# A change to a kernel

A Trainium2 kernel in Tile. Each change is traced through the code before it is run; then its result is given, and at the end why.

## The inputs

From the reference program:

~~~python
D_MODEL = 2048
BATCH = 1
SEQ = 512
DEPTH = 1
D_MIX = D_MODEL
D_CONV = D_MIX // 2
CONV_WIDTH = 3
N_HEADS = 8
HEAD_DIM = 128
D_ATTN = N_HEADS * HEAD_DIM
N_KV_HEADS = 2
GQA_GROUP = N_HEADS // N_KV_HEADS
D_KV = N_KV_HEADS * HEAD_DIM
N_BRANCH = 3
CMP_LEN = 32
CMP_STRIDE = 16
CMP_HIDDEN = 256
SLC_LEN = 64
N_SLC = 16
WINDOW = 512
Q_BLOCK = 128
ROPE_THETA = 10000.0
D_FF = 4 * D_MODEL
EPS = 1e-6
FORCE_BONUS = 1e4
D_IN = 3 * D_CONV + D_ATTN + 2 * N_BRANCH * D_KV + N_BRANCH * N_HEADS
kernel_name = "hybrid_shortconv_nsa_adaln_block"
_drawn_inputs = setup_inputs
def setup_inputs(seed: int = 0) -> dict:
    key = jax.random.key(seed)
    ks = jax.random.split(key, 24)
    f32 = jnp.float32
    def nrm(k, shape, s):
        return jax.random.normal(k, shape, f32) * s
    L = DEPTH
    return {
        "x": nrm(ks[0], (BATCH, SEQ, D_MODEL), 1.0),
        "c": nrm(ks[1], (BATCH, D_MODEL), 1.0),
        "w_ada": nrm(ks[2], (L, D_MODEL, 6 * D_MODEL), 0.5 * D_MODEL ** -0.5),
        "b_ada": nrm(ks[3], (L, 6 * D_MODEL), 0.02),
        "norm1_g": 1.0 + nrm(ks[4], (L, D_MODEL), 0.02),
        "w_in": nrm(ks[5], (L, D_MODEL, D_IN), D_MODEL ** -0.5),
        "conv_w": nrm(ks[6], (L, CONV_WIDTH, D_CONV), CONV_WIDTH ** -0.5),
        "conv_b": nrm(ks[7], (L, D_CONV), 0.02),
        "cmp_pe_k": nrm(ks[8], (L, CMP_LEN, HEAD_DIM), 0.1),
        "cmp_pe_v": nrm(ks[9], (L, CMP_LEN, HEAD_DIM), 0.1),
        "cmp_w1_k": nrm(ks[10], (L, CMP_LEN * HEAD_DIM, CMP_HIDDEN), (CMP_LEN * HEAD_DIM) ** -0.5),
        "cmp_w2_k": nrm(ks[11], (L, CMP_HIDDEN, HEAD_DIM), CMP_HIDDEN ** -0.5),
        "cmp_w1_v": nrm(ks[12], (L, CMP_LEN * HEAD_DIM, CMP_HIDDEN), (CMP_LEN * HEAD_DIM) ** -0.5),
        "cmp_w2_v": nrm(ks[13], (L, CMP_HIDDEN, HEAD_DIM), CMP_HIDDEN ** -0.5),
        "gnorm_conv_g": 1.0 + nrm(ks[14], (L, D_CONV), 0.02),
        "gnorm_attn_g": 1.0 + nrm(ks[15], (L, D_ATTN), 0.02),
        "w_out": nrm(ks[16], (L, D_MIX, D_MODEL), D_MIX ** -0.5),
        "norm2_g": 1.0 + nrm(ks[17], (L, D_MODEL), 0.02),
        "w_ff1": nrm(ks[18], (L, D_MODEL, D_FF), D_MODEL ** -0.5),
        "w_ff2": nrm(ks[19], (L, D_FF, D_MODEL), D_FF ** -0.5),
        "normf_g": 1.0 + nrm(ks[20], (D_MODEL,), 0.02),
    }
def setup_inputs(seed=0):
    import zlib
    import numpy as np
    out = dict(_drawn_inputs(seed))
    spreads = {}
    factors = {'norm1_g': 7.133,
     'conv_b': 191.53,
     'cmp_pe_k': 8.0,
     'cmp_pe_v': 13.234,
     'gnorm_conv_g': 112.316,
     'gnorm_attn_g': 109.901,
     'norm2_g': 18.091,
     'normf_g': 24.011}
    for name, (base, spread) in spreads.items():
        noise = np.random.default_rng([zlib.crc32(name.encode()), seed]).standard_normal(out[name].shape)
        drawn = base * np.exp(spread * noise) if base else spread * noise
        out[name] = __import__('jax').numpy.asarray(drawn.astype(out[name].dtype))
    for name, factor in factors.items():
        out[name] = (out[name] * factor).astype(out[name].dtype)
    return out
~~~

## The kernel

This version passes the check below. Parts that the changes do not touch are left out, as marked.

~~~python
import math
from contextlib import ExitStack
import concourse.bass as bass
import concourse.tile as tile
from concourse import mybir
from concourse._compat import with_exitstack
F32 = mybir.dt.float32
F32R = mybir.dt.float32r
BF16 = mybir.dt.bfloat16
AF = mybir.ActivationFunctionType
OP = mybir.AluOpType
AX = mybir.AxisListType
P = 128
T = 512
D = 2048
NK = D // P
HD = 128
NG = 2
NR = 4
NQ = T // P
NCMP = (T - 32) // 16 + 1
EPS = 1e-6
NEG = -1e30
SCALE = HD ** -0.5
BLOB = 1072
SLOT = 1032
NMAIN = 29
NSIDE = 7
# ... lines 29 to 32 left out
C_COS, C_SIN, C_ID, C_MASK, C_CMASK, C_ROW, C_END = 0, 512, 1024, 1152, 1280, 1408, 1409
M_SH1, M_SC1, M_G1, M_SH2, M_SC2, M_G2 = range(6)
class LazyWeights:
    def __init__(self, make, src, first):
        self.make, self.src, self.first, self.got = make, src, first, {}
    def __getitem__(self, i):
        if i not in self.got:
            self.got[i] = self.make(self.src[self.first + i])
        return self.got[i]
@with_exitstack
def hybrid_layer(ctx: ExitStack, tc: tile.TileContext, a, out):
    nc = tc.nc
    PSUM = bass.MemoryType.PSUM
    consts = ctx.enter_context(tc.tile_pool(name="consts", bufs=1))
    small = ctx.enter_context(tc.tile_pool(name="small", bufs=4))
    stage = ctx.enter_context(tc.tile_pool(name="stage", bufs=2))
    mainp = ctx.enter_context(tc.tile_pool(name="mainp", bufs=NMAIN))
    def slot(dtype=F32, name="m"):
        return mainp.tile([P, SLOT], dtype, name=name, tag="m")
    def pair(dtype=F32, name="m"):
        return slot(dtype, name)[:, :2 * T].rearrange("p (a b) -> p a b", a=2)
    def temp(shape=(P, T), dtype=F32, name="t"):
        return small.tile(list(shape), dtype, name=name, tag="t", bufs=5)
    def accum(name="sacc"):
        return small.tile([P, T], F32, name=name, tag="acc2k", bufs=2)
    def load(src, cols=1024):
        raw = stage.tile([P, BLOB], F32, name="raw", bufs=3)
        nc.sync.dma_start(out=raw[:, :cols], in_=src)
        return raw
    def weights(src, cols=1024, spare=False):
        raw = load(src, cols)
        if spare:
            wh, wl = slot(F32R, name="swh"), slot(F32R, name="swl")
        else:
            wh = stage.tile([P, BLOB], F32R, name="wh")
            wl = stage.tile([P, BLOB], F32R, name="wl")
        nc.scalar.activation(wh[:, :cols], raw[:, :cols], AF.Copy)
        nc.vector.tensor_tensor(out=wl[:, :cols], in0=raw[:, :cols], in1=wh[:, :cols].bitcast(F32),
                                op=OP.subtract)
        return wh, wl
    def split(dst, src):
        nc.scalar.activation(dst[:, 0], src, AF.Copy)
        nc.vector.tensor_tensor(out=dst[:, 1], in0=src, in1=dst[:, 0].bitcast(F32), op=OP.subtract)
    def mm3(ps, lh, ll, rh, rl, start, stop):
        nc.tensor.matmul(ps, lh, rh, start=start, stop=False)
        nc.tensor.matmul(ps, lh, rl, start=False, stop=False)
        nc.tensor.matmul(ps, ll, rh, start=False, stop=stop)
    cs = [pair(name="cs") for _ in range(2)]
    for i in range(2):
        src = a["c"][:, i * 1024:(i + 1) * 1024]
        nc.sync.dma_start(out=cs[i].rearrange("p a b -> p (a b)"),
                          in_=bass.AP(tensor=src.tensor, offset=src.offset, ap=[[0, P], [1, 1024]]))
    vec = consts.tile([P, V_END], F32, name="vec")
    nc.sync.dma_start(out=vec, in_=a["vec"][:, :V_END])
    xs = []
    for i in range(NK // 2):
        x2 = pair(name="x2")
        nc.sync.dma_start(out=x2, in_=a["xt"][i])
        xs.append(x2)
    cst = consts.tile([P, C_END - C_ID], F32, name="cst")
    nc.sync.dma_start(out=cst, in_=a["cst"][:, C_ID:])
    ident = cst[:, :P]
    cmask = cst[:, C_CMASK - C_ID:C_ROW - C_ID].rearrange("p (b n) -> p b n", b=NQ)
    rowv = cst[:, C_ROW - C_ID:]
    ident_r = consts.tile([P, P], F32R, name="ident_r")
    mask_r = consts.tile([P, P], F32R, name="mask_r")
    rot = pair(name="rot")
    cos, sin = rot[:, 0], rot[:, 1]
    ones = consts.tile([P, P], F32, name="ones")
    nc.vector.memset(ones, 1.0)
    eps = consts.tile([P, 1], F32, name="eps")
    nc.vector.memset(eps, EPS)
    mod = consts.tile([P, 96], F32, name="mod")
    aff = consts.tile([P, 2 * NK], F32, name="aff")
# ... lines 107 to 111 left out
    nc.scalar.activation(small.tile([P, 1], F32, name="junk"), eps, AF.Sqrt)
    def ada(n, early=False):
        acc = small.tile([P, 2], F32, name="acc")
# ... lines 115 to 124 left out
        nc.vector.scalar_tensor_tensor(out=mod[:, n:n + 1], in0=acc[:, 0:1], scalar=acc[:, 1:2],
                                       in1=vec[:, V_BADA + n:V_BADA + n + 1], op0=OP.add, op1=OP.add)
    def col(which, k):
        return mod[:, which * NK + k:which * NK + k + 1]
    def row_norm(bank, square, width, dst, t0=0, t1=NQ):
        total = bank()
        for t in range(t0, t1):
            nc.tensor.matmul(total[:, t:t + 1], square[:, t * P:(t + 1) * P], ones[:, 0:1],
                             start=True, stop=True)
        row_bcast(bank, total[:, t0:t1], width, dst[:, t0 * P:t1 * P])
    def row_bcast(bank, total, width, dst):
        n = total.shape[-1]
        rs = small.tile([P, NQ], F32, name="rs")[:, :n]
        nc.scalar.activation(rs, total, AF.Sqrt, scale=1.0 / width, bias=eps)
        nc.vector.reciprocal(rs, rs)
        dg = temp([P, NQ, P], name="dg")[:, :n]
        nc.vector.tensor_tensor(out=dg, in0=ident[:, None, :].to_broadcast([P, n, P]),
                                in1=rs[:, :, None].to_broadcast([P, n, P]), op=OP.mult)
        ps = bank()
        nc.tensor.matmul(ps[:, :n * P], ones, dg.rearrange("p a b -> p (a b)"), start=True, stop=True)
        nc.scalar.activation(dst, ps[:, :n * P], AF.Copy)
    def modulated(dst, x, k, which, sh):
        t = temp(name="tmod")[:, :x.shape[-1]]
        nc.scalar.activation(t, x, AF.Identity, scale=aff[:, which * NK + k:which * NK + k + 1],
                             bias=col(sh, k))
        split(dst, t)
    def scale_col(which, k, sc, g):
        nc.vector.scalar_tensor_tensor(out=aff[:, which * NK + k:which * NK + k + 1], in0=col(sc, k),
                                       scalar=1.0, in1=vec[:, g + k:g + k + 1], op0=OP.add, op1=OP.mult)
    proj = ExitStack()
    side = proj.enter_context(tc.tile_pool(name="side", bufs=NSIDE, reuse_waits="tile"))
    psp = proj.enter_context(tc.tile_pool(name="psp", bufs=8, space=PSUM))
    def bank():
        return psp.tile([P, T], F32, name="ps")
# ... lines 159 to 167 left out
    row_norm(bank, sx[:, 0], D, rb)
    def outer(ps, k, src, first, last, per=8, cut=0):
        wh, wl = weights(src)
        for n in range(per):
            s = slice((cut * per + n) * P, (cut * per + n + 1) * P)
            mm3(ps[n], wh[:, s], wl[:, s], hs[k][:, 0], hs[k][:, 1], first, last)
# ... lines 174 to 176 left out
    todo += [M_G1 * NK + k for k in range(NK)] + [w * NK + k for k in range(NK) for w in (M_SC2, M_SH2)] \
        + [M_G2 * NK + k for k in range(NK)]
    def more_ada(n, early=True):
        for _ in range(min(n, len(todo))):
            ada(todo.pop(0), early)
    for half in range(2):
        for grp in range(2):
            ps = [bank() for _ in range(8)]
            for k in range(8 * half, 8 * half + 8):
                if grp == 0:
# ... lines 187 to 194 left out
                    h = side.tile([P, 2, T], F32R, name="h") if k < NSIDE else pair(F32R, name="h_m")
# ... lines 196 to 200 left out
            for n in range(8):
                if half == 0:
                    if n % 2 == 0:
                        pp = pair(name="part")
                    part[grp, n] = pp[:, n % 2]
                    nc.scalar.activation(part[grp, n], ps[n], AF.Copy)
                else:
                    nc.vector.tensor_tensor(out=part[grp, n], in0=ps[n], in1=part[grp, n], op=OP.add)
        if half == 0:
            nc.scalar.activation(ident_r, ident, AF.Copy)
            nc.scalar.activation(mask_r, cst[:, C_MASK - C_ID:C_CMASK - C_ID], AF.Copy)
            nc.sync.dma_start(out=rot, in_=a["cst"][:, C_COS:C_ID].rearrange("p (a b) -> p a b", a=2))
    def rope(dst, ps):
        t = pair(name="rt")
        nc.vector.tensor_tensor(out=t[:, 0], in0=ps, in1=cos, op=OP.mult)
        nc.vector.tensor_tensor(out=t[0:64, 1], in0=ps[64:128], in1=sin[64:128], op=OP.mult)
        nc.vector.tensor_tensor(out=t[64:128, 1], in0=ps[0:64], in1=sin[0:64], op=OP.mult)
        nc.vector.tensor_tensor(out=dst, in0=t[:, 0], in1=t[:, 1], op=OP.add)
    def rope_split(dst, ps, scale):
        t = temp(name="rs2")
        rope(t, ps)
        nc.scalar.activation(dst[:, 0], t, AF.Copy, scale=scale)
        nc.vector.scalar_tensor_tensor(out=dst[:, 1], in0=t, scalar=scale, in1=dst[:, 0].bitcast(F32),
                                       op0=OP.mult, op1=OP.subtract)
    kc = pair(name="kc")
    vc = [part[0, 2], part[0, 3]]
    for g in range(NG):
        rope(kc[:, g], part[0, g])
    kwin = [pair(F32R, name="kwin") for _ in range(NG)]
    kslc = [consts.tile([P, 2, 32 + T], F32R, name=f"kslc{g}") for g in range(NG)]
    for g in range(NG):
        rope_split(kslc[g][:, :, 32:], part[0, 4 + g], 1.0)
        rope_split(kwin[g], part[0, 6 + g], 1.0)
    background = []
    def tick():
        if background:
            try:
                next(background[0])
            except StopIteration:
                background.pop(0)
    def project(src, tiles):
        ps = bank()
        for half in range(2):
            wh, wl = weights(src(half))
            for j in range(8):
                k = half * 8 + j
                s = slice(j * P, (j + 1) * P)
                mm3(ps, wh[:, s], wl[:, s], tiles[k][:, 0], tiles[k][:, 1], k == 0, k == NK - 1)
            tick()
            more_ada(1)
        return ps
    vcmp = consts.tile([P, NG, 2, P], F32R, name="vcmp")
    cw2 = pair(name="cw2").rearrange("p a b -> p (a b)")[:, :576]
    nc.sync.dma_start(out=cw2, in_=a["vec"][:, V_END:])
    def compress(which, src):
        pe = cw2[:, which * 32:which * 32 + 32]
        w2 = [cw2[:, 64 + (which * 2 + i) * P:64 + (which * 2 + i + 1) * P] for i in range(2)]
        parts = []
        for hf in range(2):
# ... lines 260 to 275 left out
        pc = bank()
# ... lines 277 to 291 left out
        nc.scalar.activation(tt, tt, AF.Tanh, scale=math.sqrt(2.0 / math.pi))
# ... lines 293 to 318 left out
    sacc = None
    for j in range(8):
# ... lines 321 to 323 left out
        got = []
# ... lines 325 to 337 left out
        nc.scalar.activation(z, v, AF.Identity, scale=cw[2], bias=vec[:, V_CB + j:V_CB + j + 1])
# ... lines 339 to 345 left out
        else:
            sq = temp(name="sq")
            nc.scalar.activation(sq, y, AF.Square)
            nc.vector.tensor_tensor(out=sacc, in0=sacc, in1=sq, op=OP.add)
    while background:
        tick()
    rc = accum("rc")
    row_norm(bank, sacc, 1024, rc)
    gates = consts.tile([P, NQ, NG, NR, 3], F32, name="gates")
    vv = {}
    for g in range(NG):
        pv = [bank() for _ in range(NQ)]
        for blk in range(4):
            wh, wl = weights(a["w_v"][g * 4 + blk], BLOB)
# ... lines 360 to 379 left out
    def head(n):
        q = pair(F32R, name="q")
        rope_split(q, raws[n], SCALE)
        qs.append(q)
    def mixed(j):
        y = ys[j // 2][:, j % 2]
        nc.vector.scalar_tensor_tensor(out=y, in0=y, scalar=vec[:, V_GC + j:V_GC + j + 1], in1=rc,
                                       op0=OP.mult, op1=OP.mult)
        m = pair(F32R, name="mix")
        split(m, y)
        mix.append(m)
    def between():
        for n in range(NR):
            head(n)
            yield
        for j in range(8):
            mixed(j)
            if j % 2:
                yield
# ... lines 399 to 422 left out
    pa = att.enter_context(tc.tile_pool(name="pa", bufs=8, reuse_waits="tile"))
    psw = att.enter_context(tc.tile_pool(name="psw", bufs=2, space=PSUM, reuse_waits="tile"))
    pss = att.enter_context(tc.tile_pool(name="pss", bufs=3, space=PSUM, reuse_waits="tile"))
    pst = att.enter_context(tc.tile_pool(name="pst", bufs=2, space=PSUM, reuse_waits="tile"))
    psv = att.enter_context(tc.tile_pool(name="psv", bufs=1, space=PSUM, reuse_waits="tile"))
    ssq = consts.tile([P, NG, NQ], F32, name="ssq")
    x1 = []
    def out_conv(m):
        if m % 2 == 0:
            x1.append(pair(name="x1"))
            out_conv.x = load(a["xt"][m // 2].rearrange("p a b -> p (a b)"))
        ps = psw.tile([P, T], F32, name="pw")
        wh, wl = weights(a["w_oc"][m])
        for k in range(8):
            s = slice(k * P, (k + 1) * P)
            mm3(ps, wh[:, s], wl[:, s], mix[k][:, 0], mix[k][:, 1], k == 0, k == 7)
        nc.vector.scalar_tensor_tensor(out=x1[m // 2][:, m % 2], in0=ps, scalar=col(M_G1, m),
                                       in1=out_conv.x[:, (m % 2) * T:(m % 2 + 1) * T],
                                       op0=OP.mult, op1=OP.add)
    def attention(g, qb):
        L = (qb + 1) * P
        qc = slice(qb * P, (qb + 1) * P)
        probs = {}
        pcx = small.tile([P, NR + 3, 32], F32, name="pc", bufs=2)
        nc.vector.memset(pcx[:, NR:], 0.0)
        pc = pcx[:, :NR]
        cm = cmask[:, qb]
        for b in (1, 2):
            kt = kslc[g] if b == 1 else kwin[g]
# ... lines 452 to 454 left out
            nm = small.tile([P, NR], F32, name="nm")
            sm = small.tile([P, NR], F32, name="sm")
            cf = small.tile([P, NR], F32, name="cf")
            for r in range(NR):
                q = qs[g * NR + r]
                s = pss.tile([P, T], F32, name="s")
# ... lines 461 to 466 left out
                p = pa.tile([P, T], F32, name="p")
# ... lines 468 to 477 left out
        if L == T:
            s = pss.tile([P, T], F32, name="s")
# ... lines 480 to 485 left out
        nm = small.tile([P, NR], F32, name="nm")
        sm = small.tile([P, NR], F32, name="sm")
        cf = small.tile([P, NR], F32, name="cf")
# ... lines 489 to 499 left out
        pv = psv.tile([P, T], F32, name="pv")
        for b in (1, 2):
            for kb in range(qb + 1):
                pt = pst.tile([P, T], F32, name="pt")
                for r in range(NR):
                    nc.tensor.transpose(pt[:, r * P:(r + 1) * P], probs[b, r][:, kb * P:(kb + 1) * P], ident)
                tt = pa.tile([P, 2, T], F32R, name="tt", bufs=3)
# ... lines 507 to 509 left out
            if b == 1:
                pt = pst.tile([P, T], F32, name="pt")
# ... lines 512 to 514 left out
                tt = pa.tile([P, 2, T], F32R, name="tt", bufs=3)
                split(tt, pt)
                mm3(pv, vcmp[:, g, 0], vcmp[:, g, 1], tt[:, 0], tt[:, 1], False, False)
        sq = temp(name="sq")
        nc.scalar.activation(sq, pv, AF.Square)
        for r in range(NR):
            nc.scalar.activation(ya[g * NR + r][:, qc], pv[:, r * P:(r + 1) * P], AF.Copy)
        sr = small.tile([P, P], F32, name="sr", bufs=1)
        nc.vector.tensor_reduce(out=sr, in_=sq.rearrange("p (r t) -> p t r", r=NR), axis=AX.X, op=OP.add)
        st = pst.tile([P, T], F32, name="pt")
        nc.tensor.matmul(st[:, 0:1], sr, ones[:, 0:1], start=True, stop=True)
        nc.vector.tensor_copy(ssq[:, g, qb:qb + 1], st[:, 0:1])
    for m in range(2):
        out_conv(m)
# ... lines 529 to 542 left out
    tot = small.tile([P, NQ], F32, name="tot")
    nc.vector.tensor_tensor(out=tot, in0=ssq[:, 0], in1=ssq[:, 1], op=OP.add)
    ra = accum("rc")
    row_bcast(lambda: pst.tile([P, T], F32, name="pt"), tot, 1024, ra)
    mixa = []
    for j in range(8):
# ... lines 549 to 554 left out
        if j % 4 == 0:
            out_conv(m)
            m += 1
    att.close()
    ffn = ExitStack()
    sidef = ffn.enter_context(tc.tile_pool(name="sidef", bufs=NSIDE, reuse_waits="tile"))
    psf = ffn.enter_context(tc.tile_pool(name="psf", bufs=8, space=PSUM, reuse_waits="tile"))
    def bankf():
        return psf.tile([P, T], F32, name="pf")
    halves = (slice(0, T // 2), slice(T // 2, T))
    whole = slice(0, T)
    def residual(ps, m, gate, c, sacc):
        xm = x1[m // 2][:, m % 2, c]
        nc.vector.scalar_tensor_tensor(out=xm, in0=ps[:, c], scalar=col(gate, m), in1=xm,
                                       op0=OP.mult, op1=OP.add)
        if sacc is None:
            return
        if m == 0:
            nc.scalar.activation(sacc[:, c], xm, AF.Square)
        else:
            sq = temp(name="sq")[:, c]
            nc.scalar.activation(sq, xm, AF.Square)
            nc.vector.tensor_tensor(out=sacc[:, c], in0=sacc[:, c], in1=sq, op=OP.add)
    def product(ps, w, rhs, c):
        for k in range(len(rhs)):
            wh, wl = w[k // 8]
            s = slice(k % 8 * P, (k % 8 + 1) * P)
            mm3(ps[:, c], wh[:, s], wl[:, s], rhs[k][:, 0, c], rhs[k][:, 1, c], k == 0, k == len(rhs) - 1)
    def kept(src, sides):
        raw = load(src)
        w = []
        for i in range(2):
            if sides:
                sides -= 1
                w.append(sidef.tile([P, 2, T], F32R, name="g").rearrange("p a b -> p (a b)"))
            else:
                w.append(slot(F32R, name="kw"))
        nc.scalar.activation(w[0][:, :1024], raw[:, :1024], AF.Copy)
        nc.vector.tensor_tensor(out=w[1][:, :1024], in0=raw[:, :1024], in1=w[0][:, :1024].bitcast(F32),
                                op=OP.subtract)
        return w
    sacc = accum()
    pm = [bankf() for _ in range(8)]
    for k in range(8):
        wh, wl = weights(a["w_oa"][k])
        for i in range(8):
            s = slice(i * P, (i + 1) * P)
            mm3(pm[i], wh[:, s], wl[:, s], mixa[k][:, 0], mixa[k][:, 1], k == 0, k == 7)
    for i in range(8):
        residual(pm[i], i, M_G1, whole, sacc)
    r2 = accum("rc")
    h2 = [pair(F32R, name="h2") for _ in range(NK)]
    def norm2(hf):
        c = halves[hf]
        row_norm(bankf, sacc, D, r2, 2 * hf, 2 * hf + 2)
        for k in range(NK):
            t = temp(name="xr")[:, :T // 2]
            nc.vector.tensor_tensor(out=t, in0=x1[k // 2][:, k % 2, c], in1=r2[:, c], op=OP.mult)
            modulated(h2[k][:, :, c], t, k, 1, M_SH2)
    ws = [[kept(a["w_oa2"][i], 2 if i < 3 else i == 3)] for i in range(8)]
    pm = [bankf() for _ in range(8)]
    for hf in range(2):
        for i in range(8):
            product(pm[i], ws[i], mixa, halves[hf])
            residual(pm[i], 8 + i, M_G1, halves[hf], sacc)
        norm2(hf)
    def relu2(ps, i):
        r = temp(name="relu")
        nc.scalar.activation(r, ps, AF.Relu)
        nc.vector.tensor_tensor(out=r, in0=r, in1=r, op=OP.mult)
        g = sidef.tile([P, 2, T], F32R, name="g") if i < NSIDE else pair(F32R, name="g_m")
        split(g, r)
        return g
    def emit(hf):
        c = halves[hf]
        for k in range(NK // 2):
            for m in (2 * k, 2 * k + 1):
                xm = x1[k][:, m % 2, c]
                nc.vector.scalar_tensor_tensor(out=xm, in0=xm, scalar=vec[:, V_NF + m:V_NF + m + 1],
                                               in1=rf[:, c], op0=OP.mult, op1=OP.mult)
            nc.sync.dma_start(out=out[hf, k], in_=x1[k][:, :, c])
    sacc = accum()
    rf = accum("rc")
    for fg in range(8):
        gs = []
        n = 0
        if fg == 0:
            n = 2
            ws = [[kept(a["w_f1"][2 * i + j], 2 * (j == 0)) for j in range(2)] for i in range(n)]
            pm = [bankf() for _ in range(n)]
            for i in range(n):
                product(pm[i], ws[i], h2, halves[0])
            for k in range(NK):
                for i in range(n):
                    wh, wl = ws[i][k // 8]
                    s = slice(k % 8 * P, (k % 8 + 1) * P)
                    c = halves[1]
                    mm3(pm[i][:, c], wh[:, s], wl[:, s], h2[k][:, 0, c], h2[k][:, 1, c], k == 0, k == NK - 1)
            for i in range(n):
                gs.append(relu2(pm[i], i))
        for i in range(n, 8):
            ps = bankf()
            product(ps, LazyWeights(weights, a["w_f1"], (fg * 8 + i) * 2), h2, whole)
            gs.append(relu2(ps, i))
        last = fg == 7
        for m in range(8 if last else NK):
            ps = bankf()
            product(ps, [weights(a["w_f2"][fg * NK + m])], gs, whole)
            residual(ps, m, M_G2, whole, sacc if last else None)
    ws = [[kept(a["w_f2"][7 * NK + m], 0)] for m in range(8, NK)]
    pm = [bankf() for _ in range(8)]
    for hf in range(2):
        for i in range(8):
            product(pm[i], ws[i], gs, halves[hf])
            residual(pm[i], 8 + i, M_G2, halves[hf], sacc)
        row_norm(bankf, sacc, D, rf, 2 * hf, 2 * hf + 2)
        emit(hf)
    ffn.close()
def _shape_constants(np):
    half = HD // 2
    inv = np.float32(10000.0) ** (-np.arange(0, HD, 2, dtype=np.float32) / np.float32(HD))
    ang = np.arange(T, dtype=np.float32)[None, :] * inv[:, None].astype(np.float32)
    cos, sin = np.cos(ang).astype(np.float32), np.sin(ang).astype(np.float32)
    cst = np.zeros((P, C_END), np.float32)
    cst[:half, C_COS:C_COS + T] = cst[half:, C_COS:C_COS + T] = cos
    cst[:half, C_SIN:C_SIN + T] = sin
    cst[half:, C_SIN:C_SIN + T] = -sin
    cst[:, C_ID:C_ID + P] = np.eye(P)
    i = np.arange(P)
    cst[:, C_MASK:C_MASK + P] = np.where(i[None, :] <= i[:, None], 0.0, NEG)
    n = np.arange(32)
    for b in range(NQ):
        ok = (16 * n[None, :] + 31 <= b * P + i[:, None]) & (n[None, :] < NCMP)
        cst[:, C_CMASK + b * 32:C_CMASK + (b + 1) * 32] = np.where(ok, 0.0, NEG)
    cst[:, C_ROW] = i >= 31
    return cst
def _layouts(np, x, c, w_ada, b_ada, norm1_g, w_in, conv_w, conv_b, cmp_pe_k, cmp_pe_v, cmp_w1_k,
             cmp_w2_k, cmp_w1_v, cmp_w2_v, gnorm_conv_g, gnorm_attn_g, w_out, norm2_g, w_ff1, w_ff2,
             normf_g):
    def tiles(w):
        k, n = w.shape
        h = k // 1024
        return w.reshape(h, 8, P, n // P, P).transpose(3, 0, 2, 1, 4).reshape(h * n // P, P, 1024)
    def cols(v):
        return v.reshape(-1, P).T
    w_in = w_in[0]
    d = {"cst": _shape_constants(np)}
    d["c"] = c
    d["xt"] = x[0].T.reshape(NK // 2, 2, P, T).transpose(0, 2, 1, 3)
    d["w_ada"] = w_ada[0].T.reshape(96, P, 2, 1024).transpose(0, 2, 1, 3).reshape(192, P, 1024)
    d["vec"] = np.concatenate(
        [cols(b_ada), cols(norm1_g), cols(conv_w), cols(conv_b), cols(gnorm_conv_g), cols(gnorm_attn_g),
# ... lines 707 to 717 left out
    d["cmp_w1"] = np.concatenate([w[0].reshape(8, 4, P, 256).transpose(0, 2, 1, 3).reshape(8, P, 1024)
                                  for w in (cmp_w1_k, cmp_w1_v)])
    d["w_oc"] = tiles(w_out[0][:1024])
    d["w_oa"] = w_out[0][1024:, :1024].reshape(8, P, 1024)
    d["w_oa2"] = tiles(w_out[0][1024:, 1024:])
    d["w_f1"] = tiles(w_ff1[0])
    d["w_f2"] = w_ff2[0].reshape(8, 8, P, NK, P).transpose(0, 3, 2, 1, 4).reshape(P, P, 1024)
    return d
OUT_SHAPE = (2, NK // 2, P, 2, T // 2)
def unpack(out):
    return out.transpose(0, 4, 1, 3, 2).reshape(1, T, D)
def kernel(**inputs):
    import numpy as np
# ... lines 731 to 735 left out
    args = {k[3:]: nc.dram_tensor(k, v.shape, mybir.dt.from_np(v.dtype), kind="ExternalInput").ap()
            for k, v in arrays.items()}
    out = nc.dram_tensor("out", OUT_SHAPE, F32, kind="ExternalOutput").ap()
# ... lines 739 to 743 left out
~~~

## The check

Each version is built for the chip and then run in the instruction-level simulator with its race detector on. The run must end, and the outputs must be finite and agree with the reference within bounds. A version can fail by a data race, a semaphore race, a deadlock, NaN or inf, wrong values, a read of memory that it has not written, or a refusal by the build. The simulator fills memory that was never written with NaN and refuses most reads of bytes that still belong to an earlier tile. Tile gives a tile its slot at its first write; tiles of one tag take their slots in the order in which the code first writes them, while other ready work may be reordered; a deadlock over slots is found when the kernel is built.

## Change 1, to the kernel above

~~~diff
--- before.py
+++ after.py
@@ -32,21 +32,17 @@
 V_BADA, V_N1, V_CW, V_CB, V_GC, V_GA, V_N2, V_NF, V_END = 0, 96, 112, 136, 144, 152, 160, 176, 192
 C_COS, C_SIN, C_ID, C_MASK, C_CMASK, C_ROW, C_END = 0, 512, 1024, 1152, 1280, 1408, 1409
 M_SH1, M_SC1, M_G1, M_SH2, M_SC2, M_G2 = range(6)
-class LazyWeights:
-    def __init__(self, make, src, first):
-        self.make, self.src, self.first, self.got = make, src, first, {}
-    def __getitem__(self, i):
-        if i not in self.got:
-            self.got[i] = self.make(self.src[self.first + i])
-        return self.got[i]
 @with_exitstack
 def hybrid_layer(ctx: ExitStack, tc: tile.TileContext, a, out):
     nc = tc.nc
     PSUM = bass.MemoryType.PSUM
     consts = ctx.enter_context(tc.tile_pool(name="consts", bufs=1))
     small = ctx.enter_context(tc.tile_pool(name="small", bufs=4))
-    stage = ctx.enter_context(tc.tile_pool(name="stage", bufs=2))
     mainp = ctx.enter_context(tc.tile_pool(name="mainp", bufs=NMAIN))
+    dram = ctx.enter_context(tc.tile_pool(name="dram", bufs=1, space=bass.MemoryType.DRAM))
+    front = ExitStack()
+    attc = front.enter_context(tc.tile_pool(name="attc", bufs=1))
+    stage = front.enter_context(tc.tile_pool(name="stage", bufs=2))
     def slot(dtype=F32, name="m"):
         return mainp.tile([P, SLOT], dtype, name=name, tag="m")
     def pair(dtype=F32, name="m"):
@@ -73,10 +69,10 @@
     def split(dst, src):
         nc.scalar.activation(dst[:, 0], src, AF.Copy)
         nc.vector.tensor_tensor(out=dst[:, 1], in0=src, in1=dst[:, 0].bitcast(F32), op=OP.subtract)
-    def mm3(ps, lh, ll, rh, rl, start, stop):
-        nc.tensor.matmul(ps, lh, rh, start=start, stop=False)
-        nc.tensor.matmul(ps, lh, rl, start=False, stop=False)
-        nc.tensor.matmul(ps, ll, rh, start=False, stop=stop)
+    def mm3(ps, lh, ll, rh, rl, start, stop, more=False):
+        nc.tensor.matmul(ps, lh, rh, start=start, stop=False, skip_group_check=more)
+        nc.tensor.matmul(ps, lh, rl, start=False, stop=False, skip_group_check=more)
+        nc.tensor.matmul(ps, ll, rh, start=False, stop=stop, skip_group_check=more)
     cs = [pair(name="cs") for _ in range(2)]
     for i in range(2):
         src = a["c"][:, i * 1024:(i + 1) * 1024]
@@ -89,13 +85,14 @@
         x2 = pair(name="x2")
         nc.sync.dma_start(out=x2, in_=a["xt"][i])
         xs.append(x2)
-    cst = consts.tile([P, C_END - C_ID], F32, name="cst")
-    nc.sync.dma_start(out=cst, in_=a["cst"][:, C_ID:])
-    ident = cst[:, :P]
-    cmask = cst[:, C_CMASK - C_ID:C_ROW - C_ID].rearrange("p (b n) -> p b n", b=NQ)
-    rowv = cst[:, C_ROW - C_ID:]
-    ident_r = consts.tile([P, P], F32R, name="ident_r")
-    mask_r = consts.tile([P, P], F32R, name="mask_r")
+    ident = consts.tile([P, P], F32, name="ident")
+    nc.sync.dma_start(out=ident, in_=a["cst"][:, C_ID:C_MASK])
+    cst = attc.tile([P, C_END - C_MASK], F32, name="cst")
+    nc.sync.dma_start(out=cst, in_=a["cst"][:, C_MASK:])
+    cmask = cst[:, C_CMASK - C_MASK:C_ROW - C_MASK].rearrange("p (b n) -> p b n", b=NQ)
+    rowv = cst[:, C_ROW - C_MASK:]
+    ident_r = attc.tile([P, P], F32R, name="ident_r")
+    mask_r = attc.tile([P, P], F32R, name="mask_r")
     rot = pair(name="rot")
     cos, sin = rot[:, 0], rot[:, 1]
     ones = consts.tile([P, P], F32, name="ones")
@@ -208,7 +205,7 @@
                     nc.vector.tensor_tensor(out=part[grp, n], in0=ps[n], in1=part[grp, n], op=OP.add)
         if half == 0:
             nc.scalar.activation(ident_r, ident, AF.Copy)
-            nc.scalar.activation(mask_r, cst[:, C_MASK - C_ID:C_CMASK - C_ID], AF.Copy)
+            nc.scalar.activation(mask_r, cst[:, :C_CMASK - C_MASK], AF.Copy)
             nc.sync.dma_start(out=rot, in_=a["cst"][:, C_COS:C_ID].rearrange("p (a b) -> p a b", a=2))
     def rope(dst, ps):
         t = pair(name="rt")
@@ -227,7 +224,7 @@
     for g in range(NG):
         rope(kc[:, g], part[0, g])
     kwin = [pair(F32R, name="kwin") for _ in range(NG)]
-    kslc = [consts.tile([P, 2, 32 + T], F32R, name=f"kslc{g}") for g in range(NG)]
+    kslc = [attc.tile([P, 2, 32 + T], F32R, name=f"kslc{g}") for g in range(NG)]
     for g in range(NG):
         rope_split(kslc[g][:, :, 32:], part[0, 4 + g], 1.0)
         rope_split(kwin[g], part[0, 6 + g], 1.0)
@@ -249,7 +246,7 @@
             tick()
             more_ada(1)
         return ps
-    vcmp = consts.tile([P, NG, 2, P], F32R, name="vcmp")
+    vcmp = attc.tile([P, NG, 2, P], F32R, name="vcmp")
     cw2 = pair(name="cw2").rearrange("p a b -> p (a b)")[:, :576]
     nc.sync.dma_start(out=cw2, in_=a["vec"][:, V_END:])
     def compress(which, src):
@@ -351,7 +348,7 @@
         tick()
     rc = accum("rc")
     row_norm(bank, sacc, 1024, rc)
-    gates = consts.tile([P, NQ, NG, NR, 3], F32, name="gates")
+    gates = attc.tile([P, NQ, NG, NR, 3], F32, name="gates")
     vv = {}
     for g in range(NG):
         pv = [bank() for _ in range(NQ)]
@@ -425,7 +422,7 @@
     pss = att.enter_context(tc.tile_pool(name="pss", bufs=3, space=PSUM, reuse_waits="tile"))
     pst = att.enter_context(tc.tile_pool(name="pst", bufs=2, space=PSUM, reuse_waits="tile"))
     psv = att.enter_context(tc.tile_pool(name="psv", bufs=1, space=PSUM, reuse_waits="tile"))
-    ssq = consts.tile([P, NG, NQ], F32, name="ssq")
+    ssq = attc.tile([P, NG, NQ], F32, name="ssq")
     x1 = []
     def out_conv(m):
         if m % 2 == 0:
@@ -443,7 +440,7 @@
         L = (qb + 1) * P
         qc = slice(qb * P, (qb + 1) * P)
         probs = {}
-        pcx = small.tile([P, NR + 3, 32], F32, name="pc", bufs=2)
+        pcx = attc.tile([P, NR + 3, 32], F32, name="pc", bufs=2)
         nc.vector.memset(pcx[:, NR:], 0.0)
         pc = pcx[:, :NR]
         cm = cmask[:, qb]
@@ -519,7 +516,7 @@
         nc.scalar.activation(sq, pv, AF.Square)
         for r in range(NR):
             nc.scalar.activation(ya[g * NR + r][:, qc], pv[:, r * P:(r + 1) * P], AF.Copy)
-        sr = small.tile([P, P], F32, name="sr", bufs=1)
+        sr = attc.tile([P, P], F32, name="sr")
         nc.vector.tensor_reduce(out=sr, in_=sq.rearrange("p (r t) -> p t r", r=NR), axis=AX.X, op=OP.add)
         st = pst.tile([P, T], F32, name="pt")
         nc.tensor.matmul(st[:, 0:1], sr, ones[:, 0:1], start=True, stop=True)
@@ -556,119 +553,306 @@
             out_conv(m)
             m += 1
     att.close()
+    front.close()
     ffn = ExitStack()
-    sidef = ffn.enter_context(tc.tile_pool(name="sidef", bufs=NSIDE, reuse_waits="tile"))
+    ffp = ffn.enter_context(tc.tile_pool(name="ffp", bufs=2, reuse_waits="tile"))
     psf = ffn.enter_context(tc.tile_pool(name="psf", bufs=8, space=PSUM, reuse_waits="tile"))
+    HT = T // 2
+    LO, HI = slice(0, HT), slice(HT, T)
+    halves = (LO, HI)
+    whole = slice(0, T)
     def bankf():
         return psf.tile([P, T], F32, name="pf")
-    halves = (slice(0, T // 2), slice(T // 2, T))
-    whole = slice(0, T)
-    def residual(ps, m, gate, c, sacc):
-        xm = x1[m // 2][:, m % 2, c]
-        nc.vector.scalar_tensor_tensor(out=xm, in0=ps[:, c], scalar=col(gate, m), in1=xm,
-                                       op0=OP.mult, op1=OP.add)
-        if sacc is None:
-            return
-        if m == 0:
+    def raw_blob(src):
+        raw = ffp.tile([P, 1024], F32, name="rw", bufs=6)
+        nc.sync.dma_start(out=raw, in_=src)
+        return raw
+    def hl_tile():
+        t = ffp.tile([P, 2, 1024], F32R, name="hl", bufs=3)
+        return t[:, 0], t[:, 1]
+    def hilo(dst, src):
+        nc.scalar.activation(dst[0], src, AF.Copy)
+        nc.vector.tensor_tensor(out=dst[1], in0=src, in1=dst[0].bitcast(F32), op=OP.subtract)
+        return dst
+    def square_into(sacc, xm, c, first):
+        if first:
             nc.scalar.activation(sacc[:, c], xm, AF.Square)
         else:
             sq = temp(name="sq")[:, c]
             nc.scalar.activation(sq, xm, AF.Square)
             nc.vector.tensor_tensor(out=sacc[:, c], in0=sacc[:, c], in1=sq, op=OP.add)
-    def product(ps, w, rhs, c):
-        for k in range(len(rhs)):
-            wh, wl = w[k // 8]
-            s = slice(k % 8 * P, (k % 8 + 1) * P)
-            mm3(ps[:, c], wh[:, s], wl[:, s], rhs[k][:, 0, c], rhs[k][:, 1, c], k == 0, k == len(rhs) - 1)
-    def kept(src, sides):
-        raw = load(src)
-        w = []
-        for i in range(2):
-            if sides:
-                sides -= 1
-                w.append(sidef.tile([P, 2, T], F32R, name="g").rearrange("p a b -> p (a b)"))
-            else:
-                w.append(slot(F32R, name="kw"))
-        nc.scalar.activation(w[0][:, :1024], raw[:, :1024], AF.Copy)
-        nc.vector.tensor_tensor(out=w[1][:, :1024], in0=raw[:, :1024], in1=w[0][:, :1024].bitcast(F32),
-                                op=OP.subtract)
-        return w
+    def residual(ps, m, c):
+        xm = x1[m // 2][:, m % 2, c]
+        nc.vector.scalar_tensor_tensor(out=xm, in0=ps[:, c], scalar=col(M_G1, m), in1=xm,
+                                       op0=OP.mult, op1=OP.add)
+        square_into(sacc, xm, c, m == 0)
+    x1d = [dram.tile([P, 2, T], F32, name=f"x1d{i}") for i in range(NK // 2)]
     sacc = accum()
     pm = [bankf() for _ in range(8)]
     for k in range(8):
-        wh, wl = weights(a["w_oa"][k])
+        wh, wl = hilo(hl_tile(), raw_blob(a["w_oa"][k]))
         for i in range(8):
             s = slice(i * P, (i + 1) * P)
             mm3(pm[i], wh[:, s], wl[:, s], mixa[k][:, 0], mixa[k][:, 1], k == 0, k == 7)
     for i in range(8):
-        residual(pm[i], i, M_G1, whole, sacc)
+        residual(pm[i], i, whole)
+        if i % 2:
+            nc.gpsimd.dma_start(out=x1d[i // 2], in_=x1[i // 2])
+    kept = []
+    for i in range(8):
+        if i < 3:
+            dst = hl_tile()
+        elif i == 3:
+            dst = [ffp.tile([P, 1024], F32R, name="sg", bufs=2) for _ in range(2)]
+        elif i == 4:
+            dst = [ffp.tile([P, 2, 2, HT], F32R, name="gt", bufs=3).rearrange("p a b c -> p (a b c)")
+                   for _ in range(2)]
+        else:
+            dst = [slot(F32R, name="kw")[:, :1024] for _ in range(2)]
+        kept.append(hilo(dst, raw_blob(a["w_oa2"][i])))
+    pm = [bankf() for _ in range(8)]
+    def late_out(hf):
+        c = halves[hf]
+        for i in range(8):
+            wh, wl = kept[i]
+            for k in range(8):
+                s = slice(k * P, (k + 1) * P)
+                mm3(pm[i][:, c], wh[:, s], wl[:, s], mixa[k][:, 0, c], mixa[k][:, 1, c], k == 0, k == 7)
+            residual(pm[i], 8 + i, c)
+            if i % 2:
+                j = 4 + i // 2
+                nc.gpsimd.dma_start(out=x1d[j][:, :, c], in_=x1[j][:, :, c])
+    B1, U6, T5, B2, T7, B3, T4 = range(7)
     r2 = accum("rc")
-    h2 = [pair(F32R, name="h2") for _ in range(NK)]
-    def norm2(hf):
+    tok = [[None] * 4 for _ in range(7)]
+    def tslot():
+        return slot(F32R, name="tk")[:, :4 * HT].rearrange("p (k h t) -> p k h t", k=2, h=2)
+    def tsplit(dst, src):
+        nc.scalar.activation(dst[:, :, 0], src, AF.Copy)
+        nc.vector.tensor_tensor(out=dst[:, :, 1], in0=src, in1=dst[:, :, 0].bitcast(F32), op=OP.subtract)
+    def sub(dst, x, y, op=OP.subtract):
+        nc.vector.tensor_tensor(out=dst, in0=x, in1=y, op=op)
+    def normed(kp, hf):
         c = halves[hf]
-        row_norm(bankf, sacc, D, r2, 2 * hf, 2 * hf + 2)
-        for k in range(NK):
-            t = temp(name="xr")[:, :T // 2]
-            nc.vector.tensor_tensor(out=t, in0=x1[k // 2][:, k % 2, c], in1=r2[:, c], op=OP.mult)
-            modulated(h2[k][:, :, c], t, k, 1, M_SH2)
-    ws = [[kept(a["w_oa2"][i], 2 if i < 3 else i == 3)] for i in range(8)]
-    pm = [bankf() for _ in range(8)]
-    for hf in range(2):
-        for i in range(8):
-            product(pm[i], ws[i], mixa, halves[hf])
-            residual(pm[i], 8 + i, M_G1, halves[hf], sacc)
-        norm2(hf)
-    def relu2(ps, i):
-        r = temp(name="relu")
-        nc.scalar.activation(r, ps, AF.Relu)
-        nc.vector.tensor_tensor(out=r, in0=r, in1=r, op=OP.mult)
-        g = sidef.tile([P, 2, T], F32R, name="g") if i < NSIDE else pair(F32R, name="g_m")
-        split(g, r)
-        return g
-    def emit(hf):
+        x = x1[kp]
+        t = temp((P, 2, HT), name="xr")
+        nc.vector.tensor_tensor(out=t, in0=x[:, :, c], in1=r2[:, None, c].to_broadcast([P, 2, HT]),
+                                op=OP.mult)
+        for u in range(2):
+            k = 2 * kp + u
+            nc.scalar.activation(x[:, u, c], t[:, u], AF.Identity, scale=aff[:, NK + k:NK + k + 1],
+                                 bias=col(M_SH2, k))
+    def low_tokens():
+        row_norm(bankf, sacc, D, r2, 0, 2)
+        for kp in range(8):
+            normed(kp, 0)
+            for u, i in ((0, B1), (1, B2)):
+                if kp % 2 == 0:
+                    tok[i][kp // 2] = tslot()
+                split(tok[i][kp // 2][:, kp % 2], x1[kp][:, u, LO])
+    def high_tokens(q):
+        xs2 = [x1[2 * q], x1[2 * q + 1]]
+        for j in range(2):
+            normed(2 * q + j, 1)
+        t5, t7 = temp((P, 2, HT), name="t5"), temp((P, 2, HT), name="t7")
+        for j, x in enumerate(xs2):
+            sub(t5[:, j], x[:, 0, LO], x[:, 0, HI])
+            sub(t7[:, j], x[:, 0, HI], x[:, 1, HI])
+        for i, t in ((T5, t5), (T7, t7)):
+            tok[i][q] = tslot()
+            tsplit(tok[i][q], t)
+        u6, t4 = temp((P, 2, HT), name="u6"), temp((P, 2, HT), name="t4")
+        tok[B3][q] = tslot()
+        for j, x in enumerate(xs2):
+            sub(u6[:, j], t5[:, j], x[:, 1, HI], OP.add)
+            sub(t4[:, j], x[:, 1, LO], u6[:, j])
+            split(tok[B3][q][:, j], x[:, 1, HI])
+        for i, t in ((U6, u6), (T4, t4)):
+            tok[i][q] = tslot()
+            tsplit(tok[i][q], t)
+    def operands(raw, only=None):
+        a11, a21, a22, a12 = raw
+        s1, s2 = [ffp.tile([P, 1024], F32, name="sg", bufs=2) for _ in range(2)]
+        sub(s1, a21, a22, OP.add)
+        sub(s2, s1, a11, OP.add)
+        skip = only is not None
+        if not skip:
+            yield hilo(hl_tile(), a11)
+        else:
+            yield None
+        yield hilo(hl_tile(), s2)
+        yield hilo(hl_tile(), s1)
+        if not skip:
+            yield hilo(hl_tile(), a12)
+        else:
+            yield None
+        sub(a21, a21, a11, OP.add)
+        yield hilo(hl_tile(), a21)
+        sub(s2, s2, a12, OP.add)
+        yield hilo(hl_tile(), s2)
+        yield hilo(hl_tile(), a22)
+    def run(ps, w, toks, first, last, base=0, n=8):
+        wh, wl = w
+        for k in range(n):
+            s = slice((base + k) * P, (base + k + 1) * P)
+            t = toks[k // 2][:, k % 2]
+            mm3(ps[:, :HT], wh[:, s], wl[:, s], t[:, 0], t[:, 1], first and k == 0, last and k == n - 1, True)
+    CHAIN = {B1: ("a", True, False), U6: ("b", True, False), T5: ("c", True, False),
+             B2: ("a", False, True), T7: ("b", False, False), B3: ("c", False, True),
+             T4: ("b", False, True)}
+    gd = [[[dram.tile([P, 2, 2, HT], F32R, name=f"g{f}_{i}_{j}") for j in range(2)] for i in range(7)]
+          for f in range(8)]
+    pre = {}
+    def snapshot(p):
+        p1 = ffp.tile([P, HT], F32, name="p1", bufs=3)
+        nc.scalar.activation(p1, pre[p][0][:, :HT], AF.Copy)
+        pre[p].append(p1)
+    def ahead(p, i):
+        w = hilo(hl_tile(), raw_blob(a["w_f1"][p, 0 if i == B1 else 3]))
+        if i == B1:
+            pre[p] = [bankf()]
+        run(pre[p][0], w, tok[i], i == B1, True)
+        if i == B1:
+            snapshot(p)
+    def ff1(p):
+        early = p in pre
+        raw = [raw_blob(a["w_f1"][p, b]) for b in range(4)]
+        ps = {}
+        ops = operands(raw, True if early else None)
+        x, y = temp((P, 2, HT), name="gx"), temp((P, 2, HT), name="gy")
+        for i, w in enumerate(ops):
+            ch, first, last = CHAIN[i]
+            if w is not None:
+                if first:
+                    ps[ch] = bankf()
+                    if ch == "a":
+                        pre[p] = [ps[ch]]
+                run(ps[ch], w, tok[i], first, True)
+                if i == B1:
+                    snapshot(p)
+            if i == B1:
+                ps["a"], p1 = pre[p]
+            b = ps[ch][:, :HT]
+            if i == U6:
+                sub(y[:, 1], p1, b)
+            elif i == T5:
+                sub(y[:, 0], b, p1, OP.add)
+            elif i == B2:
+                nc.scalar.activation(x[:, 0], b, AF.Relu)
+            elif i == T7:
+                sub(y[:, 0], b, y[:, 0])
+            elif i == B3:
+                sub(y[:, 1], b, y[:, 1], OP.add)
+                nc.scalar.activation(y, y, AF.Relu)
+                nc.scalar.activation(y, y, AF.Square)
+            elif i == T4:
+                sub(x[:, 1], b, p1)
+                nc.scalar.activation(x[:, 1], x[:, 1], AF.Relu)
+        nc.scalar.activation(x, x, AF.Square)
+        z, v = temp((P, 2, HT), name="gz"), temp((P, 2, HT), name="gv")
+        sub(z[:, 0], x[:, 0], y[:, 1])
+        sub(z[:, 1], y[:, 1], y[:, 0])
+        sub(v[:, 0], z[:, 0], y[:, 0], OP.add)
+        sub(v[:, 1], x[:, 1], v[:, 0])
+        for src, idx in ((x, (B1, B2)), (z, (T5, T7)), (v, (U6, T4))):
+            g = ffp.tile([P, 2, 2, HT], F32R, name="gt", bufs=3)
+            tsplit(g, src)
+            for j in range(2):
+                nc.gpsimd.dma_start(out=gd[p // 4][idx[j]][p % 4 // 2][:, p % 2], in_=g[:, j])
+        g = ffp.tile([P, 2, HT], F32R, name="gb", bufs=1)
+        split(g, y[:, 0])
+        nc.gpsimd.dma_start(out=gd[p // 4][B3][p % 4 // 2][:, p % 2], in_=g)
+    late_out(0)
+    low_tokens()
+    late_out(1)
+    ahead(0, B1)
+    row_norm(bankf, sacc, D, r2, 2, 4)
+    ahead(1, B1)
+    high_tokens(0)
+    ahead(2, B1)
+    high_tokens(1)
+    ahead(0, B2)
+    high_tokens(2)
+    ahead(1, B2)
+    ahead(2, B2)
+    high_tokens(3)
+    for p in range(32):
+        ff1(p)
+    ngate = consts.tile([P, NK], F32, name="ngate")
+    nc.vector.tensor_scalar(ngate, mod[:, M_G2 * NK:], -1.0, None, op0=OP.mult)
+    sacc = accum()
+    rf = accum("rc")
+    x1 = []
+    base = []
+    def update(m, c, src, neg=False):
+        xm = x1[m // 2][:, m % 2, c]
+        gate = ngate[:, m:m + 1] if neg else col(M_G2, m)
+        nc.vector.scalar_tensor_tensor(out=xm, in0=src, scalar=gate, in1=xm, op0=OP.mult, op1=OP.add)
+    def final(m, c):
+        square_into(sacc, x1[m // 2][:, m % 2, c], c, m == 0)
+    for f in range(8):
+        for i in range(7):
+            for j in range(2):
+                tok[i][j] = tslot()
+                nc.gpsimd.dma_start(out=tok[i][j], in_=gd[f][i][j])
+            if f == 0 and i == 1:
+                for k in range(NK // 2):
+                    x1.append(pair(name="x1"))
+                    nc.gpsimd.dma_start(out=x1[k], in_=x1d[k])
+                for k in range(2):
+                    e = slot(name="base")
+                    base += [e[:, j * HT:(j + 1) * HT] for j in range(4)]
+        last = f == 7
+        for q in range(4):
+            raw = [raw_blob(a["w_f2"][4 * f + q, b]) for b in range(4)]
+            ps = [{}, {}]
+            for i, w in enumerate(operands(raw)):
+                ch, first, end = CHAIN[i]
+                for j in range(2):
+                    mp = 2 * q + j
+                    m = 2 * mp
+                    if first:
+                        ps[j][ch] = bankf()
+                    run(ps[j][ch], w, tok[i], first, True, 4 * j, 4)
+                    b = ps[j][ch][:, :HT]
+                    if i == B1:
+                        if f == 0:
+                            nc.scalar.activation(base[mp], b, AF.Copy)
+                        else:
+                            sub(base[mp], b, base[mp], OP.add)
+                        if last:
+                            update(m, HI, base[mp])
+                            update(m + 1, HI, base[mp], True)
+                            update(m + 1, LO, base[mp], True)
+                    elif i == U6:
+                        update(m, HI, b, True)
+                    elif i == T5:
+                        update(m + 1, HI, b, True)
+                    elif i == B2:
+                        update(m, LO, b)
+                        if last:
+                            final(m, LO)
+                    elif i == T7:
+                        update(m + 1, HI, b)
+                        if last:
+                            final(m + 1, HI)
+                    elif i == B3:
+                        update(m, HI, b)
+                        if last:
+                            final(m, HI)
+                    else:
+                        update(m + 1, LO, b)
+                        if last:
+                            final(m + 1, LO)
+    for hf in (1, 0):
         c = halves[hf]
+        row_norm(bankf, sacc, D, rf, 2 * hf, 2 * hf + 2)
         for k in range(NK // 2):
             for m in (2 * k, 2 * k + 1):
                 xm = x1[k][:, m % 2, c]
                 nc.vector.scalar_tensor_tensor(out=xm, in0=xm, scalar=vec[:, V_NF + m:V_NF + m + 1],
                                                in1=rf[:, c], op0=OP.mult, op1=OP.mult)
             nc.sync.dma_start(out=out[hf, k], in_=x1[k][:, :, c])
-    sacc = accum()
-    rf = accum("rc")
-    for fg in range(8):
-        gs = []
-        n = 0
-        if fg == 0:
-            n = 2
-            ws = [[kept(a["w_f1"][2 * i + j], 2 * (j == 0)) for j in range(2)] for i in range(n)]
-            pm = [bankf() for _ in range(n)]
-            for i in range(n):
-                product(pm[i], ws[i], h2, halves[0])
-            for k in range(NK):
-                for i in range(n):
-                    wh, wl = ws[i][k // 8]
-                    s = slice(k % 8 * P, (k % 8 + 1) * P)
-                    c = halves[1]
-                    mm3(pm[i][:, c], wh[:, s], wl[:, s], h2[k][:, 0, c], h2[k][:, 1, c], k == 0, k == NK - 1)
-            for i in range(n):
-                gs.append(relu2(pm[i], i))
-        for i in range(n, 8):
-            ps = bankf()
-            product(ps, LazyWeights(weights, a["w_f1"], (fg * 8 + i) * 2), h2, whole)
-            gs.append(relu2(ps, i))
-        last = fg == 7
-        for m in range(8 if last else NK):
-            ps = bankf()
-            product(ps, [weights(a["w_f2"][fg * NK + m])], gs, whole)
-            residual(ps, m, M_G2, whole, sacc if last else None)
-    ws = [[kept(a["w_f2"][7 * NK + m], 0)] for m in range(8, NK)]
-    pm = [bankf() for _ in range(8)]
-    for hf in range(2):
-        for i in range(8):
-            product(pm[i], ws[i], gs, halves[hf])
-            residual(pm[i], 8 + i, M_G2, halves[hf], sacc)
-        row_norm(bankf, sacc, D, rf, 2 * hf, 2 * hf + 2)
-        emit(hf)
     ffn.close()
 def _shape_constants(np):
     half = HD // 2
@@ -697,6 +881,9 @@
         return w.reshape(h, 8, P, n // P, P).transpose(3, 0, 2, 1, 4).reshape(h * n // P, P, 1024)
     def cols(v):
         return v.reshape(-1, P).T
+    def quads(w):
+        w = w.reshape(-1, 2, 2, P, 1024)
+        return np.stack([w[:, 0, 0], w[:, 1, 0], w[:, 1, 1], w[:, 0, 1]], axis=1)
     w_in = w_in[0]
     d = {"cst": _shape_constants(np)}
     d["c"] = c
@@ -720,8 +907,8 @@
     d["w_oc"] = tiles(w_out[0][:1024])
     d["w_oa"] = w_out[0][1024:, :1024].reshape(8, P, 1024)
     d["w_oa2"] = tiles(w_out[0][1024:, 1024:])
-    d["w_f1"] = tiles(w_ff1[0])
-    d["w_f2"] = w_ff2[0].reshape(8, 8, P, NK, P).transpose(0, 3, 2, 1, 4).reshape(P, P, 1024)
+    d["w_f1"] = quads(w_ff1[0].reshape(8, 2, P, 32, 2, P).transpose(3, 4, 1, 2, 0, 5))
+    d["w_f2"] = quads(w_ff2[0].reshape(8, 4, 2, P, 4, 2, 2, P).transpose(0, 4, 6, 2, 3, 5, 1, 7))
     return d
 OUT_SHAPE = (2, NK // 2, P, 2, T // 2)
 def unpack(out):
~~~

### Trace

1. The hunks in order.
   - `LazyWeights` is removed. `stage` moves into a new `front` stack beside a new pool `attc`; a DRAM pool `dram` is added.
   - `mm3` gains `more`, passed as `skip_group_check`.
   - `cst` is cut into `ident` (consts) and a smaller `cst` (attc). `ident_r`, `mask_r`, `kslc`, `vcmp`, `gates`, `ssq`, `pcx` and `sr` move to attc.
   - After `att.close()` comes `front.close()`. The FFN is rewritten with pool `ffp` (tags rw 6, hl 3, sg 2, gt 3, p1 3, gb 1), `psf` with 8 banks, `x1d` and `gd` in DRAM, seven token sets in mainp, `base`, `ngate`, and new `sacc` and `rf`.
   - `quads` and the `w_f1`/`w_f2` layouts change on the host.

2. Moved constants. `cst` now starts at C_MASK, so `cst[:, :C_CMASK - C_MASK]` is the mask's 128 columns, and cmask and rowv use the same base. `ident` loads C_ID:C_MASK, 128 columns. Each is loaded by DMA before use. The later `row_bcast` needs `ident` and `ones`, both in consts, which outlives `front`. `load` and `weights` have no printed caller after `front.close()`. Closed.

3. Space during the FFN, in bytes per partition.
   - mainp: 29 × 4128 = 119712.
   - small: 5 × 2048 + 2 × 2048 = 14336, plus seven printed small tags at 128 each = 896.
   - consts: 768 + 512 + 512 + 32 + 384 + 128 + 64 = 2400.
   - ffp: 24576 + 24576 + 8192 + 12288 + 3072 + 2048 = 74752.
   - 212096, against about 212,800. The printed part fits with about 700 to spare. Left-out lines could hold another small tag, so a refusal cannot be excluded, but nothing printed exceeds the limit.

4. Do slots in mainp deadlock? Before `late_out(1)` the live slots are x1 8, mixa 8 and kept 6 (i = 5, 6, 7), which makes 22. `low_tokens` wants 8 more, so `tok[B2][3]` is number 30. It waits for kept or mixa, freed by `late_out(1)`. The matmuls of `late_out(1)` need no token. Its `sq` temps come after the `xr` temps in tag order, and those depend on r2 and x1 only. No cycle there.

5. `high_tokens(3)`: 8 low tokens + 15 + x1[6], x1[7] = 25. T5, T7 and B3 make 28, U6 29, T4 30. All reads of x1 end with `split(tok[B3][q][:, j], x[:, 1, HI])` and the `u6`/`t4` subtractions, which need none of the last two slots. x1 is then freed. After that 28 tokens stay. Closed.

6. Banks: `pm` holds 8 while `low_tokens` asks for `total`. The residual of `late_out(1)` reads `pm[0]` without needing r2, so the bank frees. In the ahead phase `pre` holds 3, and `ff1(0)` adds chains b and c for 5. In the second layer each q uses 2 × 3 = 6 of 8 banks. No cycle.

7. Temps, 5 slots: `high_tokens` keeps t5, t7, u6 and t4 together, while `xr` is released after its activation. `ff1` keeps y, x, z and v. Both fit.

8. Accumulation after a read: chain b runs U6 with start, is read, then T7 with start=False. The Trainium skill's PSUM page says a matmul without `first_mm` adds where the bit is set, and that a synchronised read in the middle of a group is allowed. Each chain has its own bank, so no other group clears its bits. Each vector instruction has one PSUM input: `sub(y[:, 1], p1, b)` has p1 in SBUF.

9. Are the signs right, given `sub(s2, s1, a11, OP.add)`? With p1 = A11·B11, Q6 = (A21+A22+A11)·(B11−B12+B22), Q5 = (A21+A22)·(B11−B12), Q7 = (A11+A21)·(B12−B22), Q3 = (A21+A22+A11+A12)·B22 and Q4 = A22·(B21−u6), Winograd's form with A11 and A12 negated gives:
   - C11 = p1 + A12·B21.
   - C12 = p1 − Q6 + Q5 + Q3.
   - C22 = Q6 + Q7 − Q5 − p1.
   - C21 = Q6 + Q7 + Q4 − p1.

   The code has y1 = p1 − b at U6, plus chain c at B3; y0 = b + p1 at T5, then b − y0 at T7; x1 = b − p1 at T4. All agree.

10. Layouts: `w_f1` gives index [p, v, u] with columns kp·128 + n, matching `toks[k // 2][:, k % 2]`. `w_f2` gives 4f+q, [v, u] and columns (4j+kk)·128, matching `run(..., 4 * j, 4)`. `gd[p // 4][...][p % 4 // 2][:, p % 2]` is a [P, 2, 256] part, the shape of `g[:, j]`. The hidden tokens z0 = x0−y1, z1 = y1−y0, v0 = z0+y0 and v1 = x1−v0 are the needed T5, T7, U6 and T4. The float32r DMAs go out on gpsimd, where the skill's DMA page allows a cast.

11. `x1d` is stored before `normed` rewrites x1 in place: the low half after `late_out(0)`, the high half after `late_out(1)`. The reload at f = 0, i = 1 precedes the first `update` in program order. `base` is copied at f = 0 and added for f = 1 to 7. Its p1 sum is applied at f = 7 with signs +, −, − for (m,HI), (m+1,HI) and (m+1,LO). Correct.

12. Is the new `sacc` written before it is added to? `sacc = accum()` takes a fresh tile of tag acc2k, and `final` calls `square_into(..., c, m == 0)`. Tracing f = 7, q = 0:
    - i = B2 (3), j = 0: `final(0, LO)`, first is True, and the Square activation writes sacc[:, LO].
    - i = B2, j = 1: `final(2, LO)` adds to LO, which is written.
    - i = T7 (4), j = 0: m = 0, so `final(m + 1, HI)` is `final(1, HI)` with first = (1 == 0) = False. It runs `sacc[:, HI] = sacc[:, HI] + sq`.

    No earlier line writes sacc[:, HI] of this tile. The first writer is `final(0, HI)` at i = B3 (5).

13. Does the order of the constants save it? `B1, U6, T5, B2, T7, B3, T4 = range(7)`, and `enumerate(operands(raw))` walks 0 to 6, so T7 precedes B3. The fp32 add at T7 on sacc and the write at B3 touch the same bytes, so the dependency keeps program order. The tile got its slot at the LO write, in a place that earlier acc2k tiles used. The HI bytes are thus an earlier tile's data.

14. What follows if the read were let through: `final(0, HI)` with first=True overwrites the HI sum, dropping the squares of rows 1 and 3 and any stale value with them. The norm would be short by 2 of 16 blocks, several percent on half the tokens. The LO half is sound: B2 starts it and T4's `final(1, LO)` comes later. The first-layer `residual` uses m == 0 first on `whole`, which is sound.

15. Weighing: the read of sacc[:, HI] at f = 7, q = 0, T7, j = 0 is certain on every schedule, and it comes before the lost squares can matter. The tight space total is only a possible earlier refusal. The forecast is a refused read of bytes this tile never wrote.

Verdict before the run: it reads memory that it has not written, or goes out of bounds (chance of passing: 3 in 100).

### Result

The version read memory that it had not written, or went out of bounds.

~~~text
RuntimeError: Attempt to read data for sbuf tensor sacc_15900 (id: 2098) accessed memory that's potentially conflicting with
  - sacc_6907 (line 53, id: 1261)
~~~

## Trying a fix

Step 12 found this fault: `sacc_15900` (id 2098) is the final `sacc`, its HI half read by `final(1, HI)` while the bytes belong to `sacc_6907` (line 53, id 1261). A repair can make that first HI square the writer; `residual` starts its sum correctly.

~~~diff
--- before.py
+++ after.py
@@ -790,5 +790,5 @@
         nc.vector.scalar_tensor_tensor(out=xm, in0=src, scalar=gate, in1=xm, op0=OP.mult, op1=OP.add)
     def final(m, c):
-        square_into(sacc, x1[m // 2][:, m % 2, c], c, m == 0)
+        square_into(sacc, x1[m // 2][:, m % 2, c], c, m == (1 if c == HI else 0))
     for f in range(8):
         for i in range(7):
~~~

LO still starts at `final(0, LO)`. HI now starts at `final(1, HI)`, and `final(0, HI)` adds at B3, so all 16 squares count once per half. The patch adds no tile; it only exchanges two writers' roles, with one `sq` temp moving from T7 to B3. The remaining risk is the final normalisation or a numerical mismatch hidden by the stop; the build and most of the run already went through. Chance of passing: 88 in 100.

The patched version passed the check.

The pass confirms that HI now starts with a write and that the check found no other fault behind the refused read; it was not run on a chip. The patch cures the fault itself, since it also removes the overwrite at B3. It gives up nothing of the change and adds no order. As the only hunk, it was tested alone.

## Why change 1 failed

The deciding rule is that the simulator refuses most reads of bytes still belonging to an earlier tile. It comes from the check and the message. In the original kernel `residual` ran with m rising from 0 on each column range, so `m == 0` was the first write. A chip would be harmed (not run): by the code, the later overwrite at B3 drops the squares of blocks 1 and 3 from the HI norm.

The trace in hindsight. Steps 12 and 13 decided it, and both hold. The space total of 212096 against about 212,800 bytes, the slot counts of 30 and the loss of 2 of 16 blocks also hold on recount.

The doubt in step 3, a refusal for space because of left-out lines, is settled: the program was built and ran. The pass of the patched version also supports the conclusions of steps 4 to 11 in the simulator. Step 11 is loose in one detail: `x1[0]` to `x1[3]` are stored whole before `late_out(0)`, and only `x1[4]` to `x1[7]` are stored by halves in `late_out`. Its conclusion stands, because every store still comes before `normed` rewrites those bytes. Step 14's lost squares were not reached by the failing run, and the patched version does not have them.

To carry over. When a change reorders the blocks that feed an accumulator, find for each range of its bytes the first call in the new order, and check that this call, whichever block it handles, writes instead of adding, or that the range was filled with zero before it.
